# A change to a kernel

A Trainium2 kernel in Tile. Each change is traced through the code before it is run; then its result is given, and at the end why.

## The inputs

From the reference program:

~~~python
D_MODEL = 1024
BATCH = 1
SEQ = 1024
DEPTH = 2
DEC_BATCH = 8
DEC_SEQ = 4
PAST_LEN = 8192
PAGE_SIZE = 128
HEAD_DIM = 64
N_HEADS = D_MODEL // HEAD_DIM
N_GLA = (5 * N_HEADS) // 16
N_RET = (5 * N_HEADS) // 16
N_RWKV = N_HEADS - N_GLA - N_RET
MIX_WIDTH = N_HEADS * HEAD_DIM
RWKV_W = N_RWKV * HEAD_DIM
GLA_DK = HEAD_DIM // 2
GLA_K = N_GLA * GLA_DK
GLA_V = N_GLA * HEAD_DIM
RET_W = N_RET * HEAD_DIM
LORA_W = max(32, int(round(1.8 * D_MODEL ** 0.5 / 32)) * 32)
LORA_A = max(32, int(round(1.8 * D_MODEL ** 0.5 / 32)) * 32)
LORA_G = max(32, int(round(0.6 * D_MODEL ** 0.8 / 32)) * 32)
GLA_LORA = 16
GLA_GATE_NORM = 16.0
CHUNK = 64
D_FF = ((8 * D_MODEL // 3 + 127) // 128) * 128
CONV_W = 3
ALPHA = (2 * DEPTH) ** 0.25
BETA = (8 * DEPTH) ** -0.25
RWKV_GN_EPS = 64e-5
LN_EPS = 1e-5
RMS_EPS = 1e-6
ROPE_BASE = 10000.0
RWKV_SIZES = (RWKV_W, RWKV_W, RWKV_W, LORA_W, LORA_A, LORA_G)
RWKV_COLS = sum(RWKV_SIZES)
GLA_COLS = sum(GLA_SIZES)
~~~

The reference program's inputs, by name, type and shape:

~~~text
x_prompt: float32 [1, 1024, 1024]
x_sample: float32 [8, 4, 1024]
state_rwkv: float32 [2, 8, 6, 64, 64]
state_shift: float32 [2, 8, 1440]
state_gla: float32 [2, 8, 5, 32, 64]
state_ret: float32 [2, 8, 5, 64, 64]
state_conv: float32 [2, 8, 2, 5632]
w_in: float32 [2, 1024, 3696]
rwkv_mu: float32 [2, 1440]
rwkv_w0: float32 [2, 384]
rwkv_bw: float32 [2, 64, 384]
rwkv_a0: float32 [2, 384]
rwkv_ba: float32 [2, 64, 384]
rwkv_bg: float32 [2, 160, 384]
rwkv_kk: float32 [2, 384]
rwkv_ka: float32 [2, 384]
rwkv_rk: float32 [2, 6, 64]
rwkv_lnw: float32 [2, 384]
rwkv_lnb: float32 [2, 384]
gla_bgk: float32 [2, 16, 160]
gla_bgk_b: float32 [2, 160]
gla_norm_w: float32 [2, 64]
w_out: float32 [2, 1024, 1024]
ln1_g: float32 [2, 1024]
ln1_b: float32 [2, 1024]
ln2_g: float32 [2, 1024]
ln2_b: float32 [2, 1024]
ffn_up: float32 [2, 1024, 5632]
ffn_conv_w: float32 [2, 3, 5632]
ffn_conv_b: float32 [2, 5632]
ffn_down: float32 [2, 2816, 1024]
~~~

## The kernel

This version passes the check below. Parts that the changes do not touch are left out, as marked.

~~~python
import math
from contextlib import ExitStack
import numpy as np
import concourse.bass as bass
import concourse.tile as tile
from concourse import mybir
from concourse._compat import with_exitstack
F32 = mybir.dt.float32
F32R = mybir.dt.float32r
I32 = mybir.dt.int32
AF = mybir.ActivationFunctionType
ALU = mybir.AluOpType
PSUM = bass.MemoryType.PSUM
DRAM = bass.MemoryType.DRAM
P = 128
DEPTH = 2
D = 1024
KD = D // P
SEQ = 1024
NSEQ = 8
NSTEP = 4
NS = NSEQ * NSTEP
T = SEQ + NS
PAST = 8192
D_FF = 2816
NJ = D_FF // P
ALPHA = (2 * DEPTH) ** 0.25
NPAIR = 3
NA = 3 + 3 * NPAIR
GW = 320
LAG = 3
WBUFS = 5
EXPM05 = math.exp(-0.5)
NB = ((0, 384), (384, 384), (768, 288))
TT = [(t // 3, (t % 3) * P, P) for t in range(6)] + [(2, NS, P), (2, NS + P, P), (2, 0, NS)]
TS = 8
PP_MU, PP_W0, PP_A0, PP_KK, PP_KA, PP_RK = 0, 12, 15, 18, 21, 24
PP_LN = 27
PP_CV = 59
NPP = PP_CV + 4 * 2 * NJ
PB_LNW, PB_LNB, PB_GNW, PB_BGK = 0, 384, 768, 832
NPB = 992
CS = {}
# ... lines 44 to 50 left out
NCS = _off
@with_exitstack
def step_kernel(ctx: ExitStack, tc: tile.TileContext, xT, wA, wB, wO, wU, wD, pp, pb, lora, bg, bgk, shT, cvT, srw, sgl, srt,
                cst, rot, yT, o_rwp, o_shp, o_glp, o_rtp, o_cvp, o_rws, o_gls, o_rts, depth=DEPTH):
    nc = tc.nc
    V, A, G, TE = nc.vector, nc.scalar, nc.gpsimd, nc.tensor
    def pool(name, bufs=1, space=None, stack=ctx):
        kw = {} if space is None else {"space": space}
        return stack.enter_context(tc.tile_pool(name=name, bufs=bufs, reuse_waits="tile", **kw))
# ... lines 60 to 64 left out
    cs = cp.tile([P, NCS], F32, name="cs")
    nc.sync.dma_start(cs, cst)
    def C(name, rows=P, r0=0):
        o, w = CS[name]
        return cs[r0:r0 + rows, o:o + w]
    ident = C("id")
    def eps(i, rows=P):
        o = CS["eps"][0] + i
        return cs[:rows, o:o + 1]
    def split(dst_h, dst_l, src, le=None):
        A.copy(dst_h, src)
        (le or G).tensor_tensor(dst_l, src, dst_h.bitcast(F32), ALU.subtract)
    def weight(ap, k, c, per, name, pl=None, bufs=WBUFS):
        out = []
        for a in range(0, k, per):
            n = per * c
            raw = wp.tile([P, 640], F32, tag="wr", name=f"{name}r{a}", bufs=2)[:, :n]
            lo = (pl or wp).tile([P, 512 if pl else 640], F32R, tag="wl", name=f"{name}l{a}", bufs=bufs)[:, :n]
            h = (pl or wp).tile([P, 512 if pl else 640], F32R, tag="wh", name=f"{name}h{a}", bufs=bufs)[:, :n]
            nc.sync.dma_start(raw.rearrange("p (a b) -> p a b", a=per), ap[:, a:a + per])
            split(h, lo, raw)
            out += [(h[:, i * c:(i + 1) * c], lo[:, i * c:(i + 1) * c]) for i in range(per)]
        return out
    def rsqrt(pl, x, mul, add):
        r, n = x.shape
        v, y, t = (pl.tile([P, 12], F32, tag=f"nw{i}", name=f"nw{i}", bufs=2)[:r, :n] for i in range(3))
        V.tensor_scalar(v, x, mul, add, ALU.mult, ALU.add)
        V.tensor_scalar(t.bitcast(I32), v.bitcast(I32), 1, None, ALU.logical_shift_right)
        V.tensor_scalar(y.bitcast(I32), t.bitcast(I32), -1.0, float(0x5f3759df), ALU.mult, ALU.add)
        for _ in range(3):
            V.tensor_tensor(t, y, y, ALU.mult)
            V.scalar_tensor_tensor(t, t, -0.5, v, ALU.mult, ALU.mult)
            V.scalar_tensor_tensor(y, t, 1.5, y, ALU.add, ALU.mult)
        return y
    def mm3(ps, lh, ll, rh, rl, first, last):
        TE.matmul(ps, lh, rh, start=first, stop=False)
        TE.matmul(ps, lh, rl, start=False, stop=False)
        TE.matmul(ps, ll, rh, start=False, stop=last)
    def xtiles(what, n):
        w = NB[n][1]
        return (xp.tile([P, KD, w], F32R, tag=f"xh{n}", name=f"{what}h{n}"), xp.tile([P, KD, w], F32R, tag=f"xl{n}", name=f"{what}l{n}"))
    def gemm_ch(w, xs, n, name):
        ps = pg.tile([P, 512], F32, tag="g", name=name)[:, :NB[n][1]]
        xh, xl = xs[n]
        for k in range(KD):
            mm3(ps, w[k][0], w[k][1], xh[:, k], xl[:, k], k == 0, k == KD - 1)
        return ps
    def pmt(name):
        return pm.tile([P, 512], F32, tag="m", name=name)
    rkvd = dp.tile([4, P, NPAIR, T], F32, name="rkvd")
    shd = dp.tile([3, P, T], F32, name="shd")
    tokd = dp.tile([9, P, 7 * GW + 160], F32, name="tokd")
    ydram = dp.tile([9, P, 384], F32, name="ydram")
    xdram = dp.tile([KD, P, T], F32, name="xdram")
    xs = []
    with tc.tile_pool(name="x0", bufs=6, reuse_waits="tile") as x0:
        for n, (o, w) in enumerate(NB):
            hl = xtiles("x", n)
            for k in range(KD):
                raw = x0.tile([P, 384], F32, tag="t", name="x0t")[:, :w]
# ... lines 125 to 127 left out
    for l in range(depth):
        last = l == depth - 1
        lstk = ExitStack()
        lp = lstk.enter_context(tc.tile_pool(name=f"lp{l}", bufs=1, reuse_waits="tile"))
        ppt = lp.tile([P, NPP], F32, tag="ppt", name="ppt")
        nc.scalar.dma_start(ppt, pp[l])
        def pc(i, rows=P, r0=0):
            return ppt[r0:r0 + rows, i:i + 1]
        pbt = lp.tile([P, NPB], F32, name="pbt")
        nc.scalar.dma_start(pbt, pb[l].partition_broadcast(P))
        lneps = lp.tile([P, 1], F32, tag="lneps", name="lneps")
        G.memset(lneps, 1e-5)
        rstk = ExitStack()
        rp = rstk.enter_context(tc.tile_pool(name=f"rp{l}", bufs=1, reuse_waits="tile"))
        pz = rstk.enter_context(tc.tile_pool(name=f"pz{l}", bufs=1, space=PSUM, reuse_waits="tile"))
        pm = rstk.enter_context(tc.tile_pool(name=f"pm{l}", bufs=3, space=PSUM, reuse_waits="tile"))
        lorat = rp.tile([P, 384], F32, name="lorat")
        nc.scalar.dma_start(lorat, lora[l])
        bgt = rp.tile([P, 2, 384], F32, name="bgt")
        nc.scalar.dma_start(bgt[:, 0], bg[l, 0:P])
        nc.scalar.dma_start(bgt[:32, 1], bg[l, P:P + 32])
        bgkt = rp.tile([48, 160], F32, name="bgkt")
        nc.scalar.dma_start(bgkt[32:48], bgk[l])
        sht = rp.tile([P, NA, 8], F32, name="sht")
        nc.scalar.dma_start(sht, shT[l])
        nsh = rp.tile([P, NA, 9], F32, name="nsh")
        plast = rp.tile([P, NA], F32, name="plast")
        dv = rp.tile([P, 24], F32, name="dv")
# ... lines 156 to 159 left out
        rkc = rp.tile([P, NPAIR, 2], F32, name="rkc")
        for j in range(NPAIR):
            V.tensor_scalar(rkc[:, j], C("h2"), pc(PP_RK + j), None, ALU.mult)
        sts = [rp.tile([P, NPAIR, P], F32, tag=f"st{i}", name=f"st{i}") for i in range(2)]
        for t in sts:
            G.memset(t, 0.0)
        def dvc(i, rows=P, r0=0):
            return dv[r0:r0 + rows, i:i + 1]
        def shifted(ps, n, m, dst, rows=P):
            W = NB[n][1]
            t = rp.tile([P, 480], F32, tag="mixt", name="mixt", bufs=1)[:rows, :W]
# ... lines 171 to 188 left out
        def log_gates(n, t):
            tts = (3 * n, 3 * n + 1, 3 * n + 2) if n < 2 else (6, 7, TS)
            zp = pmt("zp")
            z = rp.tile([P, 480], F32, tag="rn", name="z").rearrange("p (i c) -> p i c", i=3)
            e = rp.tile([P, 480], F32, tag="mixt", name="e").rearrange("p (i c) -> p i c", i=3)
# ... lines 194 to 207 left out
        for m in range(NA):
            w = weight(wA[l, m], KD, P, 4, f"wA{m}")
            j, i = divmod(m - 3, 3)
            for n, (o, W) in enumerate(NB):
                ps = gemm_ch(w, xs, n, f"pa{m}_{n}")
                t = rp.tile([P, 384], F32, tag="mx", name="mx", bufs=2)[:, :W]
# ... lines 214 to 228 left out
                if i == 1:
                    sq = rp.tile([P, 480], F32, tag="mixt", name="sq")[:, :W]
# ... lines 231 to 233 left out
                    rn = rp.tile([P, 480], F32, tag="rn", name="rn")[:, :W]
# ... lines 235 to 242 left out
        def load_sh(s, i):
            s.sh[i] = rp.tile([P, NS + 256], F32, tag=f"sh{i}", name=f"sh{i}")[:, :s.W]
            s.load(s.sh[i][:P if i < 2 else 32], shd[i, :P if i < 2 else 32])
        def rwkv_load(b):
# ... lines 247 to 250 left out
            s.cols = (((0, 768, NS),) if b == 0 else ()) + ((s.o0, b * 256 + (NS if b == 3 else 0), 256),)
            def load(dst, src):
                for d, c, w in s.cols:
                    nc.sync.dma_start(dst[..., d:d + w], src[..., c:c + w])
# ... lines 255 to 257 left out
            s.v = rp.tile([P, NPAIR, NS + 256], F32, tag="v", name="v")[:, :, :s.W]
            load(s.v, rkvd[2])
            s.ra = rp.tile([P, NPAIR, 576], F32, tag="ra", name="ra", bufs=2)
            s.pt = rp.tile([P, NPAIR, 300], F32, tag="pt", name="pt", bufs=2)
            s.bn = rp.tile([P, 3, 6], F32, tag="bn", name="bn", bufs=2)
            return s
        def rwkv_prep(s, j):
            W = s.W
            def tmp(name, tag=None, w=NS + 256, bufs=1):
                return rp.tile([P, w], F32, tag=tag or name, name=name, bufs=bufs)[:, :W if w < 300 else w]
# ... lines 268 to 282 left out
            def dn(x, q):
                return x[:, q["d"]].rearrange("p (c t) -> p c t", c=q["g"])
# ... lines 285 to 289 left out
            L = tmp("L")
# ... lines 291 to 320 left out
        def pend(s, j, c):
            return s.pt[:, j, 40 + c * 65 + 64:40 + c * 65 + 65]
        def rwkv_v(s):
            s.gm = rp.tile([P, NPAIR, 1152], F32, tag="gm", name="gm")
            s.bkt = rp.tile([P, NPAIR, 640], F32, tag="bkt", name="bkt")
            s.sav = rp.tile([P, 4, 384], F32, tag="sav", name="sav")
            s.vt = rp.tile([P, 2, 384], F32, tag="vt", name="vt")
# ... lines 328 to 334 left out
            if s.e0:
                s.savs = rp.tile([64, 384], F32, tag="mx", name="savs", bufs=2)
                s.vts = rp.tile([P, 480], F32, tag="rn", name="vts")[:NS, 0:384].unsqueeze(1)
# ... lines 338 to 369 left out
        def rwkv_solve(s):
            ns = 48 + (6 if s.e0 else 0)
            gd = dp.tile([54, 32, 32], F32, tag="gd", name="gd", bufs=2)[:ns]
            ud = dp.tile([54, 32, 32], F32, tag="ud", name="ud", bufs=2)[:ns]
            def pieces(x):
                for j in range(NPAIR):
                    g3 = s.gm[:, j, P:].rearrange("p (c t) -> p c t", t=P)
                    for d in range(2):
                        q0 = (2 * j + d) * 8
                        yield g3[d * 32:(d + 1) * 32, :, 64 + d * 32:96 + d * 32], x[q0:q0 + 8].rearrange("q s t -> s q t")
                    if s.e0:
                        yield (s.gm[0:NS, j, 0:P].rearrange("p (h i t) -> p h i t", h=2, i=2)[:, :, 1],
                               x[48 + 2 * j:50 + 2 * j].rearrange("q s t -> s q t"))
            for g, x in pieces(gd):
                nc.sync.dma_start(x, g)
            S = rp.tile([54, 32, 32], F32, tag="S", name="S")[:ns]
            nc.sync.dma_start(S, gd)
            for i in range(1, 31):
                tm = rp.tile([54, 256], F32, tag="tm", name="tm")[:ns, :i * (31 - i)].rearrange("p (a b) -> p a b", a=i)
# ... lines 389 to 397 left out
            x11 = rp.tile([P, NPAIR, NS + 256], F32, tag="v", name="x11")
# ... lines 399 to 414 left out
        def rwkv_core(Cn, gmc, savc, state, update):
            C2, w = 2 * Cn, len(gmc) * P
            zy = pz.tile([P, 512], F32, tag="zy", name="zy")
# ... lines 418 to 421 left out
            zs = rp.tile([64, 384], F32, tag="zs", name="zs")[:Cn, :w]
            A.copy(zs, zy[Cn:C2, :w])
            sp = pz.tile([P, 512], F32, tag="su", name="sp")
# ... lines 425 to 431 left out
        def prompt_chunk(s, c, st, new, ysd):
# ... lines 433 to 435 left out
            def state(zy):
                for j in range(NPAIR):
                    TE.matmul(zy[:, j * P:(j + 1) * P], s.ra[:, j, 64 + c * P:64 + (c + 1) * P], st[:, j], start=j == 0, stop=False)
            def update():
                up = pz.tile([P, 512], F32, tag="su", name="up")
                for j in range(NPAIR):
                    for h in range(2):
                        hs = slice(h * 64, h * 64 + 64)
                        TE.matmul(up[hs, j * 64:(j + 1) * 64], s.bkt[:, j, P + c * P + h * 64:P + c * P + h * 64 + 64],
                                  savc[:, j * P + h * 64:j * P + h * 64 + 64], start=True, stop=True)
                for h in range(2):
                    hs = slice(h * 64, h * 64 + 64)
                    V.tensor_tensor(new[hs, :, hs], new[hs, :, hs], up[hs, 0:192].rearrange("p (j v) -> p j v", j=NPAIR), ALU.add)
            gmc = [s.gm[:, j, P + c * 256:P + (c + 1) * 256].rearrange("p (h t) -> p h t", h=2) for j in range(NPAIR)]
            A.copy(ysd, rwkv_core(64, gmc, savc, state, update))
        def sample_chunk(s, j, ysd):
            ss = rp.tile([P, 576], F32, tag="bk", name="ss", bufs=3)[:, :512].rearrange("p (b v) -> p b v", b=8)
            nc.scalar.dma_start(ss, srw[l, j])
            savc = s.savs[:, j * P:(j + 1) * P]
            def state(out):
                am = rp.tile([P, 2, 8, 2, NS], F32, tag="S", name="am")
                for h in range(2):
                    for i in range(2):
                        V.scalar_tensor_tensor(am[:, h, :, i], s.ra[:, j, i * NS:(i + 1) * NS].unsqueeze(1).to_broadcast([P, 8, NS]),
                                               C("h2")[:, h:h + 1], C("seq").rearrange("p (b t) -> p b t", b=8), ALU.mult, ALU.mult)
                for h in range(2):
                    for b in range(8):
                        TE.matmul(out[:64, h * 64:(h + 1) * 64], am[:, h, b].rearrange("p i t -> p (i t)"), ss[:, b],
                                  start=h == 0 and b == 0, stop=False)
            gmc = s.gm[:64, j, 0:P].rearrange("p (h t) -> p h t", h=2)
            A.copy(ysd, rwkv_core(NS, [gmc], savc, state, lambda: None))
            up = pz.tile([P, 512], F32, tag="su", name="ups")
            for h in range(2):
                hs = slice(h * 64, h * 64 + 64)
                sx = rp.tile([64, 8, 64], F32, tag="S", name="sx")
# ... lines 471 to 477 left out
        def rwkv_out(s, y, bv, bn, c0, rows, dst):
            ni = y.shape[1]
            mv = rp.tile([P, 2, 6, 2], F32, tag="gmv", name="gmv", bufs=2)[:rows, :ni]
            def hv(x):
                return x.rearrange("p i (h v) -> p (i h) v", v=64)
            def bc(x):
                return x.unsqueeze(2).to_broadcast([rows, 6 * ni, 64])
            def row(o):
                return pbt[:rows, o:o + 384].unsqueeze(1).to_broadcast([rows, ni, 384])
            for i in range(ni):
                for h in range(6):
                    st = rp.tile([P, 6], F32, tag="gst", name="gst", bufs=2)[:rows]
# ... lines 490 to 506 left out
        def rwkv_front(b):
            s = rwkv_load(b)
            s.bk = [rwkv_prep(s, j) for j in range(NPAIR)]
            return s
        def rwkv_mid(s):
            rwkv_v(s)
            for j in range(NPAIR):
                rwkv_g(s, j, s.bk[j])
            rwkv_solve(s)
# ... lines 516 to 518 left out
        for b in range(4):
            load_sh(s, 1)
            load_sh(s, 2)
            if s.e0:
                yss = rp.tile([P, 480], F32, tag="mixt", name="yss")[:NS, 0:384].unsqueeze(1)
# ... lines 524 to 526 left out
            ys = rp.tile([P, 2, 384], F32, tag="ys", name="ys")
# ... lines 528 to 535 left out
        for j in range(NPAIR):
            for h in range(2):
                hs = slice(h * 64, h * 64 + 64)
                nc.sync.dma_start(o_rwp[l, j, hs], sts[cur][hs, j, hs])
        for gi in range(7):
            w = weight(wB[l, gi], KD, GW, 2, f"wB{gi}")
            for tt, (n, o, rows) in enumerate(TT):
                ps = pg.tile([P, 512], F32, tag="g", name="gt")
                xh, xl = xs[n]
                for k in range(KD):
                    mm3(ps[:, 0:GW], xh[:, k, o:o + P], xl[:, k, o:o + P], w[k][0], w[k][1], k == 0, k == KD - 1)
                t = rp.tile([P, GW], F32, tag="ev", name="ev", bufs=2)[:rows]
                ps = ps[:rows, 0:GW]
                if gi in (2, 6):
                    A.activation(t, ps, AF.Tanh, scale=0.5)
                    V.scalar_tensor_tensor(t, t, 1.0, ps, ALU.add, ALU.mult)
                else:
                    A.copy(t, ps)
                nc.sync.dma_start(tokd[tt, :rows, gi * GW:(gi + 1) * GW], t)
        rstk.close()
        gstk = ExitStack()
        gp_ = gstk.enter_context(tc.tile_pool(name=f"gp{l}", bufs=1, reuse_waits="tile"))
        pm = gstk.enter_context(tc.tile_pool(name=f"pn{l}", bufs=5, space=PSUM, reuse_waits="tile"))
        class LayerNorm:
            def __init__(self, n, acc, pl, ps):
                W = NB[n][1]
                self.n, self.pl, self.acc, self.ps = n, pl, acc, ps
                self.s1 = pl.tile([P, 384], F32, tag="s1", name="s1", bufs=2)[:, :W]
                self.s2 = pl.tile([P, 384], F32, tag="s2", name="s2", bufs=2)[:, :W]
            def add(self, k):
                acc = self.acc
                if k == 0:
                    A.activation(self.s2, acc[0], AF.Square)
                    return
                sq = self.pl.tile([P, 384], F32, tag="sq", name="sq", bufs=1)[:, :NB[self.n][1]]
                A.activation(sq, acc[k], AF.Square)
                V.tensor_tensor(self.s1, acc[0] if k == 1 else self.s1, acc[k], ALU.add)
                G.tensor_tensor(self.s2, self.s2, sq, ALU.add)
            def finish(self, gcol, out_split, name):
                s1, s2 = self.s1, self.s2
                W = NB[self.n][1]
                mp1 = self.ps("lnm")[:, :W]
                mp2 = self.ps("lnv")[:, :W]
                TE.matmul(mp1, C("ones"), s1, start=True, stop=True)
                TE.matmul(mp2, C("ones"), s2, start=True, stop=True)
                A.copy(s1, mp1)
                A.activation(s2, mp1, AF.Square)
                V.tensor_tensor(s2, mp2, s2, ALU.subtract)
                A.activation(s2, s2, AF.Ln, bias=lneps)
                A.activation(s2, s2, AF.Exp, scale=-0.5)
                hl = xtiles(name, self.n) if out_split else None
                for k, a in enumerate(self.acc):
                    V.tensor_tensor(a, a, s1, ALU.subtract)
                    V.tensor_tensor(a, a, s2, ALU.mult)
                    A.activation(a, a, AF.Identity, scale=pc(gcol + k), bias=pc(gcol + 8 + k))
                    if out_split:
                        split(hl[0][:, k], hl[1][:, k], a)
                return hl
        def hv(x):
            return x.rearrange("p (h v) -> p h v", v=64)
        def finish(op, rows, dst, gate, nw):
            sq = gp_.tile([P, GW], F32, tag="rsq", name="rsq", bufs=1)[:rows]
            A.activation(sq, op, AF.Square)
            sm = gp_.tile([P, 5], F32, tag="rsm", name="rsm", bufs=2)[:rows]
            V.tensor_reduce(sm, hv(sq), mybir.AxisListType.X, ALU.add)
            sm = rsqrt(gp_, sm, 1.0 / 64, 1e-6)
            if nw:
                G.tensor_tensor(hv(gate), hv(gate), pbt[:rows, PB_GNW:PB_GNW + 64].unsqueeze(1).to_broadcast([rows, 5, 64]), ALU.mult)
            V.tensor_tensor(hv(dst), hv(op), sm.unsqueeze(2).to_broadcast([rows, 5, 64]), ALU.mult)
            V.scalar_tensor_tensor(dst, dst, 0.5, gate, ALU.mult, ALU.mult)
        sg = gp_.tile([P, 2, 64], F32, tag="sg", name="sg")
        G.memset(sg, 0.0)
        sr = gp_.tile([P, 3, 64], F32, tag="sr", name="sr")
        G.memset(sr, 0.0)
        seq = C("seq").rearrange("p (b t) -> p b t", b=8)
        def spread(v, h):
            vx = gp_.tile([NS, 8, 64], F32, tag="vx", name="vx", bufs=1)
            V.tensor_tensor(vx, v[:, h * 64:(h + 1) * 64].unsqueeze(1).to_broadcast([NS, 8, 64]),
                            C("row8", NS).unsqueeze(2).to_broadcast([NS, 8, 64]), ALU.mult)
            return vx.rearrange("p b v -> p (b v)")
        def gla(tt, dst):
            n, o, rows = TT[tt]
            smp = tt == TS
            tk = gp_.tile([P, 3, GW], F32, tag="tg", name="tg", bufs=2)[:rows]
            nc.sync.dma_start(tk, tokd[tt, :rows, 0:3 * GW].rearrange("p (i c) -> p i c", i=3))
            v, gt = tk[:, 0], tk[:, 2]
            lg = gp_.tile([P, 160], F32, tag="lg", name="lg", bufs=2)[:rows]
            nc.sync.dma_start(lg, tokd[tt, :rows, 7 * GW:])
            bp = pmt("bp")
            TE.matmul(bp[:rows, 0:160], C("tri_s" if smp else "tri", rows), lg, start=True, stop=True)
            nb = 8 if smp else 2
            ind = C("ind8" if smp else "ind2", rows)
            TE.matmul(bp[:, 256:256 + nb], lg[:, 0:P], ind, start=True, stop=True)
            TE.matmul(bp[:32, 288:288 + nb], lg[:, P:160], ind, start=True, stop=True)
            eb = gp_.tile([P, 2, 8], F32, tag="eb", name="eb", bufs=2)[:, :, :nb]
            A.activation(eb[:, 0], bp[:, 256:256 + nb], AF.Exp)
            A.activation(eb[:32, 1], bp[:32, 288:288 + nb], AF.Exp)
            E = gp_.tile([P, GW], F32, tag="E", name="E", bufs=1)[:rows]
            A.activation(E[:, 0:P], bp[:rows, 0:P], AF.Exp, bias=eps(2, rows))
            A.activation(E[:, P:2 * P], bp[:rows, 0:P], AF.Exp, scale=-1.0)
            A.activation(E[:, 256:288], bp[:rows, P:160], AF.Exp, bias=eps(2, rows))
            A.activation(E[:, 288:320], bp[:rows, P:160], AF.Exp, scale=-1.0)
            qk = tk[:, 1]
            V.tensor_tensor(qk, qk, E, ALU.mult)
            tp = pmt("gtp")
            TE.transpose(tp[:, 0:rows], qk[:, 0:P], ident[:rows, :rows])
            TE.transpose(tp[:, P:P + rows], qk[:, P:2 * P], ident[:rows, :rows])
            TE.matmul(tp[:64, 2 * P:2 * P + rows], qk[:, 256:320], ident[:rows, :rows], start=True, stop=True)
            qT = gp_.tile([P, 8, P], F32, tag="qT", name="qT", bufs=3)[:, :, :rows]
            A.copy(qT[:, 0], tp[:, P:P + rows])
            V.tensor_tensor(qT[:, 1:5], tp[:, 0:rows].unsqueeze(1).to_broadcast([P, 4, rows]),
                            C("m4").unsqueeze(2).to_broadcast([P, 4, rows]), ALU.mult)
            A.copy(qT[:32, 5], tp[0:32, 256:256 + rows])
            A.copy(qT[:32, 6], tp[32:64, 256:256 + rows])
            def hq(h):
                return (slice(0, P), 1 + h, 0) if h < 4 else (slice(0, 32), 5, 1)
            def hk(h):
                return qk[:, P + h * 32:P + h * 32 + 32] if h < 4 else qk[:, 288:320]
            at = gp_.tile([P, 5, P], F32, tag="at", name="at", bufs=3)[:rows, :, :rows]
            mk = C("smask" if smp else "glamask", rows)
            for g0, g1 in ((0, 4), (4, 5)):
                sp = pmt("gsp")
                if g0 == 0:
                    TE.matmul(sp[:rows, 0:4 * rows].rearrange("p (h t) -> p h t", h=4), qT[:, 0], qT[:, 1:5], start=True, stop=True)
                else:
                    TE.matmul(sp[:rows, 0:rows], qT[:32, 6], qT[:32, 5], start=True, stop=True)
                V.tensor_tensor(at[:, g0:g1], sp[:rows, 0:(g1 - g0) * rows].rearrange("p (h t) -> p h t", t=rows),
                                mk.unsqueeze(1).to_broadcast([rows, g1 - g0, rows]), ALU.mult)
            yield
            op = pmt("gop")
            for h in range(5):
                TE.matmul(op[:rows, h * 64:(h + 1) * 64], at[:, h], v[:, h * 64:(h + 1) * 64], start=h == 0, stop=False)
            if smp:
                sm_ = gp_.tile([P, 3, 8, 64], F32, tag="sgs", name="sgs")
                nc.scalar.dma_start(sm_[:, 0], sgl[l, 0:P])
                nc.scalar.dma_start(sm_[:32, 1], sgl[l, P:160])
                for h in range(5):
                    hs, iq, g = hq(h)
                    pr_ = P if h < 4 else 32
                    qm = gp_.tile([P, 8, NS], F32, tag="qm", name="qm", bufs=1)
                    V.tensor_tensor(qm[:pr_], qT[:pr_, iq].unsqueeze(1).to_broadcast([pr_, 8, NS]), seq[:pr_], ALU.mult)
                    for b in range(8):
                        TE.matmul(op[:NS, h * 64:(h + 1) * 64], qm[hs, b], sm_[hs, g, b], start=False, stop=h == 4 and b == 7)
                for i, (g0, g1, pr_) in enumerate(((0, 4, P), (4, 5, 32))):
                    up = pmt("gup")
                    for h in range(g0, g1):
                        TE.matmul(up[(h - g0) * 32:(h - g0) * 32 + 32, :], hk(h), spread(v, h), start=True, stop=True)
                    u3 = up[:pr_].rearrange("p (b v) -> p b v", b=8)
                    V.tensor_tensor(sm_[:pr_, i], sm_[:pr_, i], u3, ALU.add)
                    V.tensor_tensor(sm_[:pr_, i], sm_[:pr_, i], eb[:pr_, i].unsqueeze(2).to_broadcast([pr_, 8, 64]), ALU.mult)
                nc.sync.dma_start(o_gls[l, 0:P], sm_[:, 0])
                nc.sync.dma_start(o_gls[l, P:160], sm_[:32, 1])
            else:
                for ch in range(2):
                    cr = slice(ch * 64, ch * 64 + 64)
                    for h in range(5):
                        hs, iq, g = hq(h)
                        TE.matmul(op[cr, h * 64:(h + 1) * 64], qT[hs, iq, cr], sg[hs, g], start=False, stop=h == 4)
                    up = pmt("gup")
                    for h in range(5):
                        r0 = h * 32 if h < 4 else 0
                        c0 = 0 if h < 4 else 64
                        TE.matmul(up[r0:r0 + 32, c0:c0 + 64], hk(h)[cr], v[cr, h * 64:(h + 1) * 64], start=True, stop=True)
                    for i, pr_ in ((0, P), (1, 32)):
                        V.tensor_tensor(sg[:pr_, i], sg[:pr_, i], up[:pr_, i * 64:(i + 1) * 64], ALU.add)
                        V.tensor_scalar(sg[:pr_, i], sg[:pr_, i], eb[:pr_, i, ch:ch + 1], None, ALU.mult)
            finish(op[:rows, 0:GW], rows, dst, gt, True)
        def ret(tt, dst):
            n, o, rows = TT[tt]
            smp = tt == TS
            tk = gp_.tile([P, 4, GW], F32, tag="tr", name="tr", bufs=2)[:rows]
            nc.sync.dma_start(tk, tokd[tt, :rows, 3 * GW:7 * GW].rearrange("p (i c) -> p i c", i=4))
            v, gt = tk[:, 0], tk[:, 3]
            rt = gp_.tile([P, 2, GW], F32, tag="rt", name="rt", bufs=1)[:rows]
            nc.sync.dma_start(rt, rot[tt, :rows])
            x = tk[:, 1:3].rearrange("p a c -> p (a c)").rearrange("p (h i d) -> p h i d", i=2, d=32)
            qk = gp_.tile([P, 2 * GW], F32, tag="qk", name="qk", bufs=2)[:rows]
            qv = qk.rearrange("p (h i d) -> p h i d", i=2, d=32)
            cv_ = rt[:, 0].rearrange("p (h d) -> p h d", d=32)
            sv_ = rt[:, 1].rearrange("p (h d) -> p h d", d=32)
            V.tensor_tensor(qv[:, :, 0], x[:, :, 0], cv_, ALU.mult)
            V.tensor_tensor(qv[:, :, 1], x[:, :, 1], cv_, ALU.mult)
            V.tensor_tensor(x[:, :, 0], x[:, :, 0], sv_, ALU.mult)
            G.tensor_tensor(x[:, :, 1], x[:, :, 1], sv_, ALU.mult)
            V.tensor_tensor(qv[:, :, 0], qv[:, :, 0], x[:, :, 1], ALU.subtract)
            G.tensor_tensor(qv[:, :, 1], qv[:, :, 1], x[:, :, 0], ALU.add)
            qT = gp_.tile([P, 8, P], F32, tag="qT", name="rqT", bufs=3)[:, :, :rows]
            tp = pmt("rtp")
            tp2 = pmt("rtp")
            for g in range(4):
                TE.transpose(tp[:, g * rows:(g + 1) * rows], qk[:, g * P:(g + 1) * P], ident[:rows, :rows])
            TE.transpose(tp2[:, :rows], qk[:, 512:640], ident[:rows, :rows])
            A.copy(qT[:, 0:2], tp[:, 2 * rows:4 * rows].rearrange("p (g t) -> p g t", g=2))
            for h in range(2):
                A.activation(qT[:, 2 + h:6:2], tp[:, 0:2 * rows].rearrange("p (g t) -> p g t", g=2), AF.Copy, scale=C("h2")[:, h:h + 1])
            A.copy(qT[:64, 6], tp2[0:64, :rows])
            A.copy(qT[:64, 7], tp2[64:128, :rows])
            def hx(h):
                return (slice(0, 64), 6, slice(0, 64), 2) if h == 4 else (slice(0, P), 2 + h, slice((h % 2) * 64, (h % 2) * 64 + 64), h // 2)
            def hk(h):
                return qk[:, 576:640] if h == 4 else qk[:, 256 + h * 64:320 + h * 64]
            at = gp_.tile([P, 5, P], F32, tag="at", name="at", bufs=3)[:rows, :, :rows]
            mk = C("smask" if smp else "retmask", rows)
            sp = pmt("rsp")
            sp2 = pmt("rsp")
            for g in range(2):
                TE.matmul(sp[:rows, 2 * g * rows:2 * (g + 1) * rows].rearrange("p (h t) -> p h t", h=2), qT[:, g], qT[:, 2 + 2 * g:4 + 2 * g],
                          start=True, stop=True)
            TE.matmul(sp2[:rows, 0:rows], qT[:64, 7], qT[:64, 6], start=True, stop=True)
            V.tensor_tensor(at[:, 0:4], sp[:rows, 0:4 * rows].rearrange("p (h t) -> p h t", t=rows),
                            mk.unsqueeze(1).to_broadcast([rows, 4, rows]), ALU.mult)
            V.tensor_tensor(at[:, 4], sp2[:rows, 0:rows], mk, ALU.mult)
            yield
            op = pmt("rop")
            for h in range(5):
                TE.matmul(op[:rows, h * 64:(h + 1) * 64], at[:, h], v[:, h * 64:(h + 1) * 64], start=h == 0, stop=False)
            if smp:
                sm_ = gp_.tile([P, 3, 8, 64], F32, tag="sgs", name="srs")
# ... lines 754 to 756 left out
                for h in range(5):
                    hs, iq, _, g = hx(h)
                    g_ = P if g < 2 else 64
                    qm = gp_.tile([P, 8, NS], F32, tag="qm", name="rqm", bufs=1)
                    V.tensor_tensor(qm[:g_], qT[:g_, iq].unsqueeze(1).to_broadcast([g_, 8, NS]), seq[:g_], ALU.mult)
                    for b in range(8):
                        TE.matmul(op[:NS, h * 64:(h + 1) * 64], qm[hs, b], sm_[hs, g, b], start=False, stop=h == 4 and b == 7)
                for g in range(3):
                    g_ = P if g < 2 else 64
                    up = pmt("rup")
                    for h in range(2 * g, min(2 * g + 2, 5)):
                        TE.matmul(up[hx(h)[2], :], hk(h), spread(v, h), start=True, stop=True)
                    o4 = CS["gend4"][0] + g
                    V.tensor_tensor(sm_[:g_, g], sm_[:g_, g], up[:g_].rearrange("p (b v) -> p b v", b=8), ALU.add)
                    V.tensor_scalar(sm_[:g_, g], sm_[:g_, g], cs[:g_, o4:o4 + 1], None, ALU.mult)
                    nc.sync.dma_start(o_rts[l, g * P:g * P + g_], sm_[:g_, g])
            else:
                for h in range(5):
                    hs, iq, _, g = hx(h)
                    TE.matmul(op[:, h * 64:(h + 1) * 64], qT[hs, iq], sr[hs, g], start=False, stop=h == 4)
                up = pmt("rup")
                for h in range(5):
                    _, _, hs, g = hx(h)
                    TE.matmul(up[hs, g * 64:(g + 1) * 64], hk(h), v[:, h * 64:(h + 1) * 64], start=True, stop=True)
                u3 = up[:, 0:192].rearrange("p (g v) -> p g v", g=3)
                V.tensor_tensor(sr[:, 0:2], sr[:, 0:2], u3[:, 0:2], ALU.add)
                V.tensor_tensor(sr[:64, 2], sr[:64, 2], u3[:64, 2], ALU.add)
            finish(op[:rows, 0:GW], rows, dst, gt, False)
        xsrc = xT if l == 0 else xdram
        x1 = [None] * 3
        def yrows(tt, yt, ys_):
            _, to, rows = TT[tt]
            for g in range(2):
                tp = pmt("ytp")[:, 0:4 * rows].rearrange("p (k t) -> p k t", k=4)
                for k in range(4):
                    TE.transpose(tp[:, k], yt[:, (4 * g + k) * P:(4 * g + k + 1) * P], ident[:rows, :rows])
                h_, l_ = (ys_[i][:, 4 * g:4 * g + 4, to:to + rows] for i in range(2))
                A.copy(h_, tp)
                V.tensor_tensor(l_, tp, h_.bitcast(F32), ALU.subtract)
        def out_proj(n, ysx):
            o, W = NB[n]
            acc = [gp_.tile([P, 384], F32, tag="ac", name="ac", bufs=8)[:, :W] for _ in range(KD)]
            ln = LayerNorm(n, acc, gp_, pmt)
            for m in range(KD):
                w = weight(wO[l, m], KD, P, 4, f"wO{m}")
                xr = gp_.tile([P, 384], F32, tag="xr", name="xr", bufs=2)[:, :W]
                nc.scalar.dma_start(xr, xsrc[m, :, o:o + W])
                ps = gemm_ch(w, ysx, n, f"po{m}")
                V.scalar_tensor_tensor(acc[m], xr, ALPHA, ps, ALU.mult, ALU.add)
                ln.add(m)
            x1[n] = ln.finish(PP_LN, True, "x1")
        todo = []
        def run(keep):
            while len(todo) > keep:
                f = todo.pop(0)
                if hasattr(f, "__next__"):
                    for _ in f:
                        pass
                else:
                    f()
        for n in range(3):
            ysx = [None] * 3
            ysx[n] = xtiles("y", n)
            for tt in (range(3 * n, 3 * n + 3) if n < 2 else (TS, 6, 7)):
                _, to, rows = TT[tt]
                yt = gp_.tile([P, D], F32, tag="yt", name="yt", bufs=2)[:rows]
                nc.sync.dma_start(yt[:, 0:384], ydram[tt, :rows])
                for f in (gla(tt, yt[:, 384:704]), ret(tt, yt[:, 704:1024])):
                    next(f)
                    todo.append(f)
                    run(LAG)
                todo.append(lambda tt=tt, yt=yt, y=ysx[n]: yrows(tt, yt, y))
            todo.append(lambda n=n, ysx=ysx: out_proj(n, ysx))
        run(0)
        nc.sync.dma_start(o_glp[l, 0:P], sg[:, 0])
        nc.sync.dma_start(o_glp[l, P:160], sg[:32, 1])
        for g in range(3):
            g_ = P if g < 2 else 64
            og = CS["gend"][0] + g
            V.tensor_scalar(sr[:g_, g], sr[:g_, g], cs[:g_, og:og + 1], None, ALU.mult)
            nc.sync.dma_start(o_rtp[l, g * P:g * P + g_], sr[:g_, g])
        gstk.close()
        fstk = ExitStack()
        fp = fstk.enter_context(tc.tile_pool(name=f"fp{l}", bufs=1, reuse_waits="tile"))
        pd = fstk.enter_context(tc.tile_pool(name=f"pd{l}", bufs=5, space=PSUM, reuse_waits="tile"))
        acc = [[fp.tile([P, w], F32, tag=f"acc{n}", name=f"acc{n}", bufs=8) for _ in range(KD)] for n, (o, w) in enumerate(NB)]
        cvt = fp.tile([P, 2 * NJ, 16], F32, tag="cvt", name="cvt")
        nc.scalar.dma_start(cvt, cvT[l])
        ncv = fp.tile([P, 2 * NJ, 18], F32, tag="ncv", name="ncv")
        def up_conv(t, i, n, w, prev):
            W = NB[n][1]
            ps = gemm_ch(w, x1, n, f"pu{t}")
            u = fp.tile([P, 386], F32, tag="u", name="u", bufs=3)
            if n == 0:
                G.memset(u[:, 0:2], 0.0)
            elif n == 1:
                G.tensor_copy(u[:, 0:2], prev[:, 384:386])
            if n < 2:
                A.copy(u[:, 2:386], ps)
                rg = [(u[:, 0:386], 384, 0, False)]
            else:
                s = u[:, 0:48].rearrange("p (b t) -> p b t", b=8)
                G.tensor_copy(s[:, :, 0:2], cvt[:, t].rearrange("p (b t) -> p b t", b=8))
                G.tensor_copy(u[:, 48:50], prev[:, 384:386])
                A.copy(s[:, :, 2:6], ps[:, 0:NS].rearrange("p (b t) -> p b t", b=8))
                A.copy(u[:, 50:306], ps[:, NS:288])
                rg = [(s, 4, 0, True), (u[:, 48:306], 256, NS, False)]
                G.tensor_copy(ncv[:, t, 0:2], u[:, 304:306])
                G.tensor_copy(ncv[:, t, 2:18].rearrange("p (b t) -> p b t", b=8), s[:, :, 4:6])
            c = fp.tile([P, 384], F32, tag=f"c{i}", name="c", bufs=4 if i == 0 else 2)
# ... lines 867 to 877 left out
        GRP = 2
        lns = [None] * 3
        xs = [None] * 3
        for g0 in range(0, NJ, GRP):
            hs_, wd_ = [], []
            for j in range(g0, min(g0 + GRP, NJ)):
# ... lines 884 to 891 left out
                for n in range(3):
                    c, prev = up_conv(j + NJ, 1, n, w, prev)
                    V.tensor_tensor(c, ca[n], c, ALU.mult)
                    hh = fp.tile([P, NB[n][1]], F32R, tag=f"hh{n}", name="hh", bufs=2)
                    hl_ = fp.tile([P, NB[n][1]], F32R, tag=f"hl{n}", name="hl", bufs=2)
# ... lines 897 to 900 left out
            def down(m, n):
                ps = pd.tile([P, 512], F32, tag="d", name="pd")[:, :NB[n][1]]
                for i in range(len(hs_)):
                    mm3(ps, wd_[i][m][0], wd_[i][m][1], hs_[i][n][0], hs_[i][n][1], i == 0, i == len(hs_) - 1)
                if g0 == 0:
                    V.scalar_tensor_tensor(acc[n][m], x1[n][0][:, m].bitcast(F32), ALPHA, ps, ALU.mult, ALU.add)
                    V.scalar_tensor_tensor(acc[n][m], x1[n][1][:, m].bitcast(F32), ALPHA, acc[n][m], ALU.mult, ALU.add)
                else:
                    V.tensor_tensor(acc[n][m], acc[n][m], ps, ALU.add)
# ... lines 910 to 915 left out
            for n, (o, W) in enumerate(NB):
                ln = LayerNorm(n, acc[n], fp, lambda name: pd.tile([P, 512], F32, tag="d", name=name))
# ... lines 918 to 925 left out
_A_COLS = []
# ... lines 927 to 936 left out
_A_COLS = np.array(_A_COLS)
_GL, _RT = 1440, 2416
_r = lambda a, b: list(range(a, b))
_B_COLS = np.array(_r(_GL + 320, _GL + 640)
# ... lines 941 to 945 left out
_TOK = np.concatenate([np.arange(768), 1024 + np.arange(NS), np.arange(768, 1024)])
def _pad_cols(a, cols):
    out = np.zeros(a.shape[:-1] + (len(cols),), a.dtype)
    ok = cols >= 0
    out[..., ok] = a[..., cols[ok]]
    return out
def _consts():
    c = np.zeros((P, NCS), np.float64)
    def put(name, a):
        o, w = CS[name]
        a = np.asarray(a, np.float64).reshape(a.shape[0], -1)
        assert a.shape[1] == w, (name, a.shape)
        c[:a.shape[0], o:o + w] = a
# ... lines 959 to 963 left out
    put("rkmask", np.tile(np.concatenate([s <= t, s < t], 1), (2, 1)) * 1.0)
    s, t = np.arange(NS)[:, None], np.arange(NS)[None]
    blk = s // 4 == t // 4
    put("rkmask_s", np.tile(np.concatenate([blk & (s <= t), blk & (s < t)], 1), (2, 1)) * 1.0)
    sq = (np.arange(8)[:, None] == np.arange(NS)[None] // 4) * 1.0
    put("seq", np.tile(sq.reshape(1, -1), (P, 1)))
    put("row8", np.tile(sq.T, (4, 1)))
# ... lines 971 to 980 left out
    put("scan", np.tile(np.concatenate([np.arange(NS) % 4 != 0, np.arange(256) % 64 != 0]) * 1.0, (P, 1)))
    put("eps", np.tile(np.array([[64e-5, 1e-6, math.log(32 ** -0.5), 1.0, 8 * math.log(2.0)]]), (P, 1)))
# ... lines 983 to 994 left out
        rows = TT[tt][2]
# ... lines 996 to 1007 left out
def host_inputs(inp):
    f = {k: np.asarray(v) for k, v in inp.items()}
    L = DEPTH
    x = np.concatenate([f["x_prompt"].reshape(SEQ, D), f["x_sample"].reshape(NS, D)])[_TOK]
    d = {"xT": x.T.reshape(KD, P, T)}
    def tiles(w, m):
        return w.reshape(L, KD, P, m, -1).transpose(0, 3, 2, 1, 4)
# ... lines 1015 to 1037 left out
OUTS = {"yT": (KD, P, T), "o_rwp": (DEPTH, 3, P, 64), "o_shp": (DEPTH, P, NA, 9), "o_glp": (DEPTH, 160, 64), "o_rtp": (DEPTH, 320, 64),
        "o_cvp": (DEPTH, P, 2 * NJ, 18), "o_rws": (DEPTH, 3, P, 8, 64), "o_gls": (DEPTH, 160, 8, 64), "o_rts": (DEPTH, 320, 8, 64)}
def host_outputs(o):
    L = DEPTH
# ... lines 1042 to 1051 left out
    rtp = o["o_rtp"].reshape(L, 1, 5, 64, 64)
# ... lines 1053 to 1055 left out
def kernel(**inputs):
# ... lines 1057 to 1060 left out
    for name, a in host_inputs(inputs).items():
        arrays[f"in_{name}_dram"] = a
        args[name] = nc.dram_tensor(f"in_{name}_dram", a.shape, mybir.dt.from_np(a.dtype), kind="ExternalInput").ap()
    for name, shape in OUTS.items():
        args[name] = nc.dram_tensor(f"out_{name}_dram", shape, F32, kind="ExternalOutput").ap()
# ... lines 1066 to 1070 left out
~~~

## The check

Each version is built for the chip and then run in the instruction-level simulator with its race detector on. The run must end, and the outputs must be finite and agree with the reference within bounds. A version can fail by a data race, a semaphore race, a deadlock, NaN or inf, wrong values, a read of memory that it has not written, or a refusal by the build. The simulator fills memory that was never written with NaN and refuses most reads of bytes that still belong to an earlier tile. Tile gives a tile its slot at its first write; tiles of one tag take their slots in the order in which the code first writes them, while other ready work may be reordered; a deadlock over slots is found when the kernel is built.

## Change 1, to the kernel above

~~~diff
--- before.py
+++ after.py
@@ -555,7 +555,11 @@
         rstk.close()
         gstk = ExitStack()
         gp_ = gstk.enter_context(tc.tile_pool(name=f"gp{l}", bufs=1, reuse_waits="tile"))
-        pm = gstk.enter_context(tc.tile_pool(name=f"pn{l}", bufs=5, space=PSUM, reuse_waits="tile"))
+        pn = gstk.enter_context(tc.tile_pool(name=f"pn{l}", bufs=1, space=PSUM, reuse_waits="tile"))
+        def front(name):
+            return pn.tile([P, 512], F32, tag="f", name=name, bufs=3)
+        def back(name):
+            return pn.tile([P, 512], F32, tag="b", name=name, bufs=2)
         class LayerNorm:
             def __init__(self, n, acc, pl, ps):
                 W = NB[n][1]
@@ -594,14 +598,15 @@
         def hv(x):
             return x.rearrange("p (h v) -> p h v", v=64)
         def finish(op, rows, dst, gate, nw):
-            sq = gp_.tile([P, GW], F32, tag="rsq", name="rsq", bufs=1)[:rows]
-            A.activation(sq, op, AF.Square)
+            A.copy(dst, op)
+            sq = gp_.tile([P, GW], F32, tag="rsq", name="rsq", bufs=2)[:rows]
+            A.activation(sq, dst, AF.Square)
             sm = gp_.tile([P, 5], F32, tag="rsm", name="rsm", bufs=2)[:rows]
             V.tensor_reduce(sm, hv(sq), mybir.AxisListType.X, ALU.add)
             sm = rsqrt(gp_, sm, 1.0 / 64, 1e-6)
             if nw:
                 G.tensor_tensor(hv(gate), hv(gate), pbt[:rows, PB_GNW:PB_GNW + 64].unsqueeze(1).to_broadcast([rows, 5, 64]), ALU.mult)
-            V.tensor_tensor(hv(dst), hv(op), sm.unsqueeze(2).to_broadcast([rows, 5, 64]), ALU.mult)
+            V.tensor_tensor(hv(dst), hv(dst), sm.unsqueeze(2).to_broadcast([rows, 5, 64]), ALU.mult)
             V.scalar_tensor_tensor(dst, dst, 0.5, gate, ALU.mult, ALU.mult)
         sg = gp_.tile([P, 2, 64], F32, tag="sg", name="sg")
         G.memset(sg, 0.0)
@@ -621,7 +626,7 @@
             v, gt = tk[:, 0], tk[:, 2]
             lg = gp_.tile([P, 160], F32, tag="lg", name="lg", bufs=2)[:rows]
             nc.sync.dma_start(lg, tokd[tt, :rows, 7 * GW:])
-            bp = pmt("bp")
+            bp = front("bp")
             TE.matmul(bp[:rows, 0:160], C("tri_s" if smp else "tri", rows), lg, start=True, stop=True)
             nb = 8 if smp else 2
             ind = C("ind8" if smp else "ind2", rows)
@@ -637,7 +642,7 @@
             A.activation(E[:, 288:320], bp[:rows, P:160], AF.Exp, scale=-1.0)
             qk = tk[:, 1]
             V.tensor_tensor(qk, qk, E, ALU.mult)
-            tp = pmt("gtp")
+            tp = front("gtp")
             TE.transpose(tp[:, 0:rows], qk[:, 0:P], ident[:rows, :rows])
             TE.transpose(tp[:, P:P + rows], qk[:, P:2 * P], ident[:rows, :rows])
             TE.matmul(tp[:64, 2 * P:2 * P + rows], qk[:, 256:320], ident[:rows, :rows], start=True, stop=True)
@@ -653,16 +658,22 @@
                 return qk[:, P + h * 32:P + h * 32 + 32] if h < 4 else qk[:, 288:320]
             at = gp_.tile([P, 5, P], F32, tag="at", name="at", bufs=3)[:rows, :, :rows]
             mk = C("smask" if smp else "glamask", rows)
-            for g0, g1 in ((0, 4), (4, 5)):
-                sp = pmt("gsp")
-                if g0 == 0:
-                    TE.matmul(sp[:rows, 0:4 * rows].rearrange("p (h t) -> p h t", h=4), qT[:, 0], qT[:, 1:5], start=True, stop=True)
-                else:
-                    TE.matmul(sp[:rows, 0:rows], qT[:32, 6], qT[:32, 5], start=True, stop=True)
-                V.tensor_tensor(at[:, g0:g1], sp[:rows, 0:(g1 - g0) * rows].rearrange("p (h t) -> p h t", t=rows),
-                                mk.unsqueeze(1).to_broadcast([rows, g1 - g0, rows]), ALU.mult)
+            sp = front("gsp")
+            TE.matmul(sp[:rows, 0:4 * rows].rearrange("p (h t) -> p h t", h=4), qT[:, 0], qT[:, 1:5], start=True, stop=True)
+            TE.matmul(tp[:rows, 384:384 + rows], qT[:32, 6], qT[:32, 5], start=True, stop=True)
+            V.tensor_tensor(at[:, 0:4], sp[:rows, 0:4 * rows].rearrange("p (h t) -> p h t", t=rows),
+                            mk.unsqueeze(1).to_broadcast([rows, 4, rows]), ALU.mult)
+            V.tensor_tensor(at[:, 4], tp[:rows, 384:384 + rows], mk, ALU.mult)
             yield
-            op = pmt("gop")
+            op = back("gop")
+            if not smp:
+                up = [op[:, GW:GW + P], back("gup")[:, 0:P]]
+                for ch in range(2):
+                    cr = slice(ch * 64, ch * 64 + 64)
+                    for h in range(5):
+                        r0 = h * 32 if h < 4 else 0
+                        c0 = 0 if h < 4 else 64
+                        TE.matmul(up[ch][r0:r0 + 32, c0:c0 + 64], hk(h)[cr], v[cr, h * 64:(h + 1) * 64], start=True, stop=True)
             for h in range(5):
                 TE.matmul(op[:rows, h * 64:(h + 1) * 64], at[:, h], v[:, h * 64:(h + 1) * 64], start=h == 0, stop=False)
             if smp:
@@ -677,7 +688,7 @@
                     for b in range(8):
                         TE.matmul(op[:NS, h * 64:(h + 1) * 64], qm[hs, b], sm_[hs, g, b], start=False, stop=h == 4 and b == 7)
                 for i, (g0, g1, pr_) in enumerate(((0, 4, P), (4, 5, 32))):
-                    up = pmt("gup")
+                    up = back("gup")
                     for h in range(g0, g1):
                         TE.matmul(up[(h - g0) * 32:(h - g0) * 32 + 32, :], hk(h), spread(v, h), start=True, stop=True)
                     u3 = up[:pr_].rearrange("p (b v) -> p b v", b=8)
@@ -691,13 +702,8 @@
                     for h in range(5):
                         hs, iq, g = hq(h)
                         TE.matmul(op[cr, h * 64:(h + 1) * 64], qT[hs, iq, cr], sg[hs, g], start=False, stop=h == 4)
-                    up = pmt("gup")
-                    for h in range(5):
-                        r0 = h * 32 if h < 4 else 0
-                        c0 = 0 if h < 4 else 64
-                        TE.matmul(up[r0:r0 + 32, c0:c0 + 64], hk(h)[cr], v[cr, h * 64:(h + 1) * 64], start=True, stop=True)
                     for i, pr_ in ((0, P), (1, 32)):
-                        V.tensor_tensor(sg[:pr_, i], sg[:pr_, i], up[:pr_, i * 64:(i + 1) * 64], ALU.add)
+                        V.tensor_tensor(sg[:pr_, i], sg[:pr_, i], up[ch][:pr_, i * 64:(i + 1) * 64], ALU.add)
                         V.tensor_scalar(sg[:pr_, i], sg[:pr_, i], eb[:pr_, i, ch:ch + 1], None, ALU.mult)
             finish(op[:rows, 0:GW], rows, dst, gt, True)
         def ret(tt, dst):
@@ -706,7 +712,7 @@
             tk = gp_.tile([P, 4, GW], F32, tag="tr", name="tr", bufs=2)[:rows]
             nc.sync.dma_start(tk, tokd[tt, :rows, 3 * GW:7 * GW].rearrange("p (i c) -> p i c", i=4))
             v, gt = tk[:, 0], tk[:, 3]
-            rt = gp_.tile([P, 2, GW], F32, tag="rt", name="rt", bufs=1)[:rows]
+            rt = gp_.tile([P, 2, GW], F32, tag="rt", name="rt", bufs=2)[:rows]
             nc.sync.dma_start(rt, rot[tt, :rows])
             x = tk[:, 1:3].rearrange("p a c -> p (a c)").rearrange("p (h i d) -> p h i d", i=2, d=32)
             qk = gp_.tile([P, 2 * GW], F32, tag="qk", name="qk", bufs=2)[:rows]
@@ -720,8 +726,8 @@
             V.tensor_tensor(qv[:, :, 0], qv[:, :, 0], x[:, :, 1], ALU.subtract)
             G.tensor_tensor(qv[:, :, 1], qv[:, :, 1], x[:, :, 0], ALU.add)
             qT = gp_.tile([P, 8, P], F32, tag="qT", name="rqT", bufs=3)[:, :, :rows]
-            tp = pmt("rtp")
-            tp2 = pmt("rtp")
+            tp = front("rtp")
+            tp2 = front("rtp")
             for g in range(4):
                 TE.transpose(tp[:, g * rows:(g + 1) * rows], qk[:, g * P:(g + 1) * P], ident[:rows, :rows])
             TE.transpose(tp2[:, :rows], qk[:, 512:640], ident[:rows, :rows])
@@ -736,17 +742,20 @@
                 return qk[:, 576:640] if h == 4 else qk[:, 256 + h * 64:320 + h * 64]
             at = gp_.tile([P, 5, P], F32, tag="at", name="at", bufs=3)[:rows, :, :rows]
             mk = C("smask" if smp else "retmask", rows)
-            sp = pmt("rsp")
-            sp2 = pmt("rsp")
+            sp = front("rsp")
             for g in range(2):
                 TE.matmul(sp[:rows, 2 * g * rows:2 * (g + 1) * rows].rearrange("p (h t) -> p h t", h=2), qT[:, g], qT[:, 2 + 2 * g:4 + 2 * g],
                           start=True, stop=True)
-            TE.matmul(sp2[:rows, 0:rows], qT[:64, 7], qT[:64, 6], start=True, stop=True)
+            TE.matmul(tp2[:rows, 256:256 + rows], qT[:64, 7], qT[:64, 6], start=True, stop=True)
             V.tensor_tensor(at[:, 0:4], sp[:rows, 0:4 * rows].rearrange("p (h t) -> p h t", t=rows),
                             mk.unsqueeze(1).to_broadcast([rows, 4, rows]), ALU.mult)
-            V.tensor_tensor(at[:, 4], sp2[:rows, 0:rows], mk, ALU.mult)
+            V.tensor_tensor(at[:, 4], tp2[:rows, 256:256 + rows], mk, ALU.mult)
             yield
-            op = pmt("rop")
+            op = back("rop")
+            if not smp:
+                for h in range(5):
+                    _, _, hs, g = hx(h)
+                    TE.matmul(op[hs, GW + g * 64:GW + (g + 1) * 64], hk(h), v[:, h * 64:(h + 1) * 64], start=True, stop=True)
             for h in range(5):
                 TE.matmul(op[:rows, h * 64:(h + 1) * 64], at[:, h], v[:, h * 64:(h + 1) * 64], start=h == 0, stop=False)
             if smp:
@@ -763,7 +772,7 @@
                         TE.matmul(op[:NS, h * 64:(h + 1) * 64], qm[hs, b], sm_[hs, g, b], start=False, stop=h == 4 and b == 7)
                 for g in range(3):
                     g_ = P if g < 2 else 64
-                    up = pmt("rup")
+                    up = back("rup")
                     for h in range(2 * g, min(2 * g + 2, 5)):
                         TE.matmul(up[hx(h)[2], :], hk(h), spread(v, h), start=True, stop=True)
                     o4 = CS["gend4"][0] + g
@@ -774,11 +783,7 @@
                 for h in range(5):
                     hs, iq, _, g = hx(h)
                     TE.matmul(op[:, h * 64:(h + 1) * 64], qT[hs, iq], sr[hs, g], start=False, stop=h == 4)
-                up = pmt("rup")
-                for h in range(5):
-                    _, _, hs, g = hx(h)
-                    TE.matmul(up[hs, g * 64:(g + 1) * 64], hk(h), v[:, h * 64:(h + 1) * 64], start=True, stop=True)
-                u3 = up[:, 0:192].rearrange("p (g v) -> p g v", g=3)
+                u3 = op[:, GW:512].rearrange("p (g v) -> p g v", g=3)
                 V.tensor_tensor(sr[:, 0:2], sr[:, 0:2], u3[:, 0:2], ALU.add)
                 V.tensor_tensor(sr[:64, 2], sr[:64, 2], u3[:64, 2], ALU.add)
             finish(op[:rows, 0:GW], rows, dst, gt, False)
@@ -787,7 +792,7 @@
         def yrows(tt, yt, ys_):
             _, to, rows = TT[tt]
             for g in range(2):
-                tp = pmt("ytp")[:, 0:4 * rows].rearrange("p (k t) -> p k t", k=4)
+                tp = front("ytp")[:, 0:4 * rows].rearrange("p (k t) -> p k t", k=4)
                 for k in range(4):
                     TE.transpose(tp[:, k], yt[:, (4 * g + k) * P:(4 * g + k + 1) * P], ident[:rows, :rows])
                 h_, l_ = (ys_[i][:, 4 * g:4 * g + 4, to:to + rows] for i in range(2))
@@ -796,7 +801,7 @@
         def out_proj(n, ysx):
             o, W = NB[n]
             acc = [gp_.tile([P, 384], F32, tag="ac", name="ac", bufs=8)[:, :W] for _ in range(KD)]
-            ln = LayerNorm(n, acc, gp_, pmt)
+            ln = LayerNorm(n, acc, gp_, front)
             for m in range(KD):
                 w = weight(wO[l, m], KD, P, 4, f"wO{m}")
                 xr = gp_.tile([P, 384], F32, tag="xr", name="xr", bufs=2)[:, :W]
@@ -826,7 +831,10 @@
                     todo.append(f)
                     run(LAG)
                 todo.append(lambda tt=tt, yt=yt, y=ysx[n]: yrows(tt, yt, y))
-            todo.append(lambda n=n, ysx=ysx: out_proj(n, ysx))
+            if n:
+                todo.append(lambda n=n - 1, y=prev: out_proj(n, y))
+            prev = ysx
+        todo.append(lambda: out_proj(2, prev))
         run(0)
         nc.sync.dma_start(o_glp[l, 0:P], sg[:, 0])
         nc.sync.dma_start(o_glp[l, P:160], sg[:32, 1])
~~~

### Trace

1. The diff, in order.
 - Pool `pn`: tag "f" with 3 bufs and tag "b" with 2 replace five "m" banks.
 - `finish`: `A.copy(dst, op)` first, then Square and multiply read `dst`; `rsq` goes to 2 bufs.
 - `gla` front half: `bp`, `tp`, `sp` from "f"; the head-4 score goes to `tp[:rows, 384:384 + rows]`.
 - `gla` back half: `op` from "b"; prompt state products move ahead, chunk 0 into `op[:, 320:448]`, chunk 1 into a second "b" tile.
 - `ret`: `rt` gets 2 bufs; head-4 score goes to `tp2[:rows, 256:...]`; state products go to `op[hs, 320:512]`.
 - `yrows` and `LayerNorm` in `out_proj` use "f"; `out_proj(n)` is queued one block later through `prev`.

2. PSUM count and leftover names. Three plus two is five banks, equal to the old pool. `pmt` still closes over `pm`, which now stays the closed `pm{l}` pool in this phase. The printed callers here (`bp`, `gtp`, `gsp`, `gop`, `gup`, the `r*` names, `ytp`, `lnm`, `lnv`) all moved to `front` or `back`. `log_gates` runs while `pm{l}` is open. Lines 754-756 of `ret` are left out.

3. Does the head-4 score in `tp` destroy the transposes? For 128 rows the columns used are 0:128, 128:256, 256:384 on 64 partitions, then 384:512, which ends at the bank's 512th fp32. The new matmul has `start=True`; the Trainium skill's PSUM page says that this clears bits over the bank and quadrants but leaves data alone. Moreover its operands `qT[:32, 6]` and `qT[:32, 5]` are the copies out of `tp`, so those reads come earlier. The V read of `tp` is a one-PSUM-input multiply with `mk` in SBUF. In `ret`, columns 0:128 and 256:384 of `tp2` are disjoint too. Nothing is lost.

4. State products in the `op` bank, `gla`. Chunk 0 writes h=0..3 to partitions 0, 32, 64, 96 at columns 320:384, and h=4 to partitions 0:32 at 384:448. Each is complete with `start=True, stop=True`. Then `at` h=0 has `start=True` over 128 partitions: bits cleared in all four quadrants, columns 0:64 overwritten. h=1..4 have `start=False` on columns 64:320, whose bits are now clear, so they overwrite as intended. Later `op[cr, ...]` matmuls add. Nothing after the products writes columns 320:448.

 Would a read of columns with cleared bits be refused? The kernel's existing `bp` does the same: three `start=True` products in one bank, all read afterwards. The bits steer matmuls, not reads.

5. Does the interleaving of V with the open `op` group race? In chunk 0, TE writes `op[0:64, ...]`, then V reads `up[0]` from the same bank, then TE writes `op[64:128, ...]` using the updated `sg`. The second set of matmuls needs V's result through `sg`. V's read against the first set is two engines on one bank within one tile, an overlap that Tile orders. The PSUM page permits a synchronised read in the middle of a group. The chunk 1 product lies in its own bank.

6. Row tiles. The chunk 0 products contract partitions 0:64 and land in `op`; chunk 1 contracts 64:128 and lands in `gup`. Different row tiles thus write different banks. The following `at` matmuls in `op` contract all 128 rows, so they share row group 0 with the products. In `ret`, `hk(h)` and `v` span all 128 rows. No pair of separate row tiles meets in a bank.

7. `ret` products. `hx` gives h=0..3 both halves of g=0 and 1, columns 320:448 complete on 128 partitions; h=4 fills partitions 0:64 at 448:512. `u3[:, 0:2]` and `u3[:64, 2]` read exactly those bytes. 320 + 192 = 512, which ends the bank.

8. Can three "f" slots deadlock? `gla`: `bp` dies after the Exp reads; `tp` lives to `at[:, 4]`; `sp` to `at[:, 0:4]`. `ret` takes `tp`, `tp2`, `sp`: three at most, and none is needed across `yield`. `yrows` holds one at a time, LayerNorm two. Each tile's readers need no later "f" tile beyond those three.

9. Can two "b" slots deadlock? Prompt `gla`: `op` and `gup`, with no third. Prompt `ret`: `op` alone. The sample paths hold `op` plus successive `up` tiles. The last `op` matmul precedes the first `up`, and the copy that frees `op` does not depend on any `up`; each `up` is read by V straight away. Either slot can therefore come free. `A.copy(dst, op)` also releases `op` before the norm chain.

10. Queue by hand. After tt 0 it is [g0, r0, y0]; after tt 1 [y0, g1, r1, y1]. At tt 2, g2's front runs with `at` live for g1, r1, g2: three slots. Then y0 and g1 pop; r2's front has r1, g2, r2 live: three again. `yt` for tt 2 waits for y0, emitted a little later; y0 needs `yt` 0 and an "f" slot, and g2's fronts do not read `yt`. That order existed before with the shared tag.

 At n=1, without `out_proj(0)`, the queue stays in this steady form. After tt 5 it is [y4, g5, r5, y5, out_proj(0)]; on tt 8 three pop, leaving [y5, out_proj(0), g8], so `at` live is g5, r5, g8, then at most three.

11. Does the delay break `prev` or the x slots? At n=1 the lambda binds `n=0, y=prev`, where `prev` is block 0's `ysx`; at n=2, block 1's. The final lambda reads `prev` late, but `run(0)` follows immediately with `prev` = block 2's. The later `c, prev = up_conv(...)` comes after. Tags `xh{n}` and `xl{n}` differ per n, so y0 waiting longer blocks neither y1 nor y2; x1 for n is written after `gemm_ch` has read y for that n. `ac` (8 bufs) is used by one `out_proj` after another.

12. `finish`. `dst` is `yt` columns 384:704 or 704:1024, disjoint from the DMA's 0:384. The copy writes 320 columns before Square reads them; the in-place multiply has the same shape and value as before. ScalarE may read PSUM and write SBUF.

13. Space. Growth is 1280 bytes for `rsq` and 2560 for `rt`, 3840 per partition. `gp_` adds up to about 95 KB from the printed tiles; the whole total cannot be formed, because `NCS` and the lines opening the outer pools are left out.

14. Forecast. The riskiest new access is V's read of `up[0]` in the bank where `op` is still accumulating; it is closed by disjoint columns 320:448, by Tile's same-bank ordering and by the following matmuls' need of `sg`. A residue remains in the space total and in slot scheduling. No printed line gives a failure, so a pass is expected.

Verdict before the run: it passes the check (chance of passing: 83 in 100).

### Result

The version passed the check.

## Why change 1 passed

A near version failed with a data race:

~~~text
PsumBankConflict: PSUM bank conflict (core 0): PE WRITE(gup_6497) and the earlier PE WRITE(gup_6497) both use PSUM bank 6, partitions 0-31, and nothing orders them: the earlier instruction is PE instruction #3446 and engine PE is only synchronized with PE instructions through #3438. PSUM collision: two Tensor Engine matmuls from different row tiles (stationary operands at SBUF partitions 0 and 64, tiling mode 64x32) write the same PSUM bank quadrant (partitions 0-31 and 0-31) without ordering. The PE array runs different row tiles of one tiling mode concurrently; on trn2 this is NRT error 1004 (PSUM_COLLISION) at 4 or more fp32 columns per matmul and silently wrong sums at 1-2 columns.
[cut]
~~~

From that version to this one:

~~~diff
--- before.py
+++ after.py
@@ -666,13 +666,13 @@
             V.tensor_tensor(at[:, 4], tp[:rows, 384:384 + rows], mk, ALU.mult)
             yield
+            op = back("gop")
             if not smp:
-                up = back("gup")
+                up = [op[:, GW:GW + P], back("gup")[:, 0:P]]
                 for ch in range(2):
                     cr = slice(ch * 64, ch * 64 + 64)
                     for h in range(5):
                         r0 = h * 32 if h < 4 else 0
-                        c0 = ch * 128 + (0 if h < 4 else 64)
-                        TE.matmul(up[r0:r0 + 32, c0:c0 + 64], hk(h)[cr], v[cr, h * 64:(h + 1) * 64], start=True, stop=True)
-            op = back("gop")
+                        c0 = 0 if h < 4 else 64
+                        TE.matmul(up[ch][r0:r0 + 32, c0:c0 + 64], hk(h)[cr], v[cr, h * 64:(h + 1) * 64], start=True, stop=True)
             for h in range(5):
                 TE.matmul(op[:rows, h * 64:(h + 1) * 64], at[:, h], v[:, h * 64:(h + 1) * 64], start=h == 0, stop=False)
@@ -704,5 +704,5 @@
                         TE.matmul(op[cr, h * 64:(h + 1) * 64], qT[hs, iq, cr], sg[hs, g], start=False, stop=h == 4)
                     for i, pr_ in ((0, P), (1, 32)):
-                        V.tensor_tensor(sg[:pr_, i], sg[:pr_, i], up[:pr_, ch * 128 + i * 64:ch * 128 + (i + 1) * 64], ALU.add)
+                        V.tensor_tensor(sg[:pr_, i], sg[:pr_, i], up[ch][:pr_, i * 64:(i + 1) * 64], ALU.add)
                         V.tensor_scalar(sg[:pr_, i], sg[:pr_, i], eb[:pr_, i, ch:ch + 1], None, ALU.mult)
             finish(op[:rows, 0:GW], rows, dst, gt, True)
~~~

The riskiest place is the prompt state products of `gla`, now issued for both chunks back to back. `hk(h)[cr]` puts the stationary operand at SBUF partition 0 for `ch` 0 and 64 for `ch` 1, and both chunks write partitions 0-31 (h=0 and h=4).

The near version had one `up = back("gup")` and parted the chunks only by columns, `c0 = ch * 128 + ...`. Its message names two `gup` writes in bank 6, partitions 0-31, row tiles 0 and 64, mode 64x32, with no order between them. The pair is a `ch` 0 and a `ch` 1 product, since only `hk(h)[cr]` with `ch` 1 starts a `gup` stationary operand at partition 64; the message gives no head.

Here `up = [op[:, GW:GW + P], back("gup")[:, 0:P]]` gives chunk 0 the `op` bank and chunk 1 another. The rule comes from the message and the PSUM page: different row tiles of one tiling mode must not write one bank and quadrant unordered, disjoint columns notwithstanding. The kernel before change 1 took a fresh `up = pmt("gup")` per chunk.

Sharing the `op` bank is sound: all `op` matmuls have operands starting at partition 0, and the later `start=h == 0` clears bits, not the finished columns 320:448, which nothing writes again.

The trace in hindsight. The forecast was right. Step 6 decided it: chunk 0 products "land in `op`" and chunk 1 "lands in `gup`", which is exactly what the near version lacked. Step 4 closed the cost of that placement, the cleared bits over columns 320:448. Step 14 named a different access, V's read of `up[0]`, as riskiest, though the row tiles of step 6 were the place that broke nearby.

Steps 2 and 13 rest partly on left-out lines: the remaining users of `pmt` and the space total. The recount agrees: 1280 + 2560 = 3840 bytes of growth, and about 95 KB for `gp_`. The pass settles the space and slot doubts for this build; the chip was not run.

To carry over. When partial-row matmuls are moved next to each other, check the start partition of each stationary operand: unordered writes from different row tiles of one tiling mode need different PSUM banks or quadrants, and disjoint columns are not enough.
